# A change to a kernel

A Trainium2 kernel in raw Bass. Each change is traced through the code before it is run; then its result is given, and at the end why.

## The inputs

From the reference program:

~~~python
D_MODEL = 1024
BATCH = 1
SEQ = 512
DEPTH = 2
MIX_WIDTH = D_MODEL
PLE_DIM = 256
QBLOCK = 128
EPS = 1e-6
W_A = MIX_WIDTH // 4
POOL_WINDOWS = (2, 4, 8, 16)
N_POOL_GROUPS = 4
POOL_GC = W_A // N_POOL_GROUPS
W_B = MIX_WIDTH - W_A
DV_B = 128
H_B = W_B // DV_B
DK_B = DV_B // 2
B_ROT = DK_B // 4
ROPE_THETA = 500000.0
W_C = MIX_WIDTH // 2
DV_C = 128
H_C = W_C // DV_C
D_NOPE = 128
D_ROPE = 64
DQK_C = D_NOPE + D_ROPE
Q_LORA = 256
KV_LORA = 128
MLA_THETA = 10000.0
W_D = MIX_WIDTH - W_C
DK_D = 128
DV_D = 128
H_D = W_D // DV_D
CONV_K = 4
CHUNK = 64
CONV_CH = H_D * (2 * DK_D + DV_D)
EVEN_WIDTHS = (W_A, W_A, 2 * H_B * DK_B, 2 * H_B * DK_B, H_B * DV_B, W_B)
ODD_WIDTHS = (Q_LORA, KV_LORA, D_ROPE, W_C, CONV_CH, H_D, H_D, W_D)
N_MIXERS = 2
N_META = 16
BLOCK = 128
NEG_INF = -1e30
FOX_HEADS = 16
FOX_HEAD_DIM = D_MODEL // FOX_HEADS
FOX_IN = 3 * D_MODEL + FOX_HEADS
FOX_FORGET_BIAS = 2.0
HG_HEADS = 8
HG_KEY_DIM = 128
HG_VAL_DIM = D_MODEL // HG_HEADS
TOP_K = 2
def setup_inputs(seed=0):
    out = dict(first_inputs(seed))
    for name, value in second_inputs(seed + 1).items():
        if name != "x":
            out[name + "_2"] = value
    return out
def setup_inputs(seed=0):
    import zlib
    import numpy as np
    out = dict(_drawn_inputs(seed))
    spreads = {}
    factors = {'ev_pool_scale': 7.374,
     'ev_q_norm': 5.483,
     'ev_k_norm': 5.06,
     'ev_subln': 4.211,
     'od_q_a_norm': 8.0,
     'od_kv_a_norm': 8.0,
     'od_q_norm': 8.0,
     'od_k_norm': 8.0,
     'od_a_log': 2.766,
     'od_o_norm': 7.001,
     'meta_tokens_2': 3.446,
     'fox_norm_2': 6.846,
     'fox_b_f_2': 4.09,
     'fox_q_norm_2': 6.543,
     'fox_k_norm_2': 8.0,
     'hg_norm_2': 5.93,
     'hg_b_f_2': 29.049,
     'hg_lb_logits_2': 4.099,
     'hg_o_norm_2': 8.0,
     'moe_norm_2': 3.715,
     'moe_b_grp_2': 8.0,
     'moe_b_rt_2': 5.928}
    for name, (base, spread) in spreads.items():
        noise = np.random.default_rng([zlib.crc32(name.encode()), seed]).standard_normal(out[name].shape)
        drawn = base * np.exp(spread * noise) if base else spread * noise
        out[name] = jnp.asarray(drawn.astype(out[name].dtype))
    for name, factor in factors.items():
        out[name] = (out[name] * factor).astype(out[name].dtype)
    return out
~~~

## The kernel

This version passes the check below. Parts that the changes do not touch are left out, as marked.

~~~python
import math
import concourse.bass as bass
import numpy as np
from concourse import mybir
from collections import namedtuple
from contextlib import ExitStack
F32 = mybir.dt.float32
I32 = mybir.dt.int32
ALU = mybir.AluOpType
ACT = mybir.ActivationFunctionType
AX = mybir.AxisListType
P = 128
# ... lines 13 to 24 left out
HC, DNOPE, DROPE = 4, 128, 64
# ... lines 26 to 59 left out
    at, out = {}, []
    n = 0
    for k, v in c.items():
        at[k] = (n, v.shape[1])
# ... lines 64 to 69 left out
    def up(self, step=1):
        self.count += step
        return self.sem, step
    def at(self, n):
        return self.sem, self.base + n
# ... lines 75 to 85 left out
        self.small = sb("small", [P, 1024])
# ... lines 87 to 117 left out
    def take(self, *shape):
        n = int(np.prod(shape))
        ap = self.arena[:, self.top:self.top + n]
        self.top += n
        assert self.top <= self.arena_cols, (self.top, self.arena_cols)
        if len(shape) == 2:
            ap = ap.rearrange("p (a b) -> p a b", a=shape[0])
        if len(shape) == 3:
            ap = ap.rearrange("p (a b c) -> p a b c", a=shape[0], b=shape[1])
        return ap
# ... lines 128 to 266 left out
def inverse_root(g, pool, out, sums, scale, chain, done, times=None):
# ... lines 268 to 303 left out
def stage_out(g, tiles, chunks, ring_upto, src=None, scratch=None, ahead=None):
    nc = g.nc
    mark = g.top
    ready, copied, shared, added, summed, padded, parted, gathered, led = g.sig(
# ... lines 308 to 324 left out
    at = {job: i + 1 for i, job in enumerate(order)}
# ... lines 326 to 460 left out
def stage_ple(g, layer, chunks, proj_chunk, tiles, gain, ring_upto):
# ... lines 462 to 465 left out
    copied, taken, summed, weighted = g.sig("values_copied", "bank_read_by_vector", "block_sums_ready", "weight_sums_ready")
# ... lines 467 to 480 left out
    at = {job: i + 1 for i, job in enumerate(s for s in steps if s[0] in range(1, 8))}
# ... lines 482 to 490 left out
    with nc.Block() as block:
# ... lines 492 to 566 left out
        def _(act):
# ... lines 568 to 585 left out
            def scale(t):
# ... lines 587 to 590 left out
                nc.scalar.activation(rows[0:n, nth[t] % 2, :], g.h[0:n, t, :], ACT.Copy, scale=rs[0:n, nth[t]:nth[t] + 1]).then_inc(*scaled.up())
# ... lines 592 to 612 left out
        def _(dve):
# ... lines 614 to 632 left out
            def take(n, p):
                dve.wait_ge(*ready.at(at[n, p]))
                dve.wait_ge(*copied.at(p + 1))
                dst = value(p, {6: 3, 5: 7}.get(n, n))
                if n in (7, 3):
                    dve.wait_ge(*taken.at(taken_at[{7: 5, 3: 6}[n], p]))
                nc.vector.tensor_tensor(dst, dst if n in (7, 3) else first[:, p, :], where(n, p), ALU.add).then_inc(*taken.up())
# ... lines 640 to 700 left out
def stage_even_in(g, chunks, ring_upto):
# ... lines 702 to 719 left out
    copied, taken, widened = g.sig("values_copied", "values_taken", "block_sums_ready")
# ... lines 721 to 758 left out
    with nc.Block() as block:
        @block.tensor
        def _(pe):
            def turn(i):
                pe.wait_ge(*rotated.at(i + 1))
                if i >= 2:
                    pe.wait_ge(*placed.at(i - 1))
                for j in range(3):
                    last = nc.tensor.transpose(g.psum[:, 6 + i % 2, j * P:(j + 1) * P], qn[:, i % 2, j * P:(j + 1) * P], g.c("identity"))
                last.then_inc(*transposed.up())
            def product(m, n, p):
# ... lines 770 to 778 left out
                if n == 2:
                    pe.wait_ge(*copied.at(copied_at(m, p)))
# ... lines 781 to 853 left out
        def _(act):
# ... lines 855 to 863 left out
            def place(i):
                m, n, p = of_job[i]
                dst, half, t = (g.e_qT, g.e_kT)[m], C[n][1], tile_of(i)
                act.wait_ge(*transposed.at(i + 1))
                nc.scalar.activation(dst[:, 3 * half:3 * half + 3, (t - 1) * P:t * P], g.psum[:, 6 + i % 2, 0:384].rearrange("p (h n) -> p h n", h=3), ACT.Copy).then_inc(*placed.up())
            def copy(m, p):
# ... lines 870 to 874 left out
                for n in (7, 3, 4):
                    nc.scalar.activation(value(m, n, p), X(p), ACT.Copy).then_inc(*copied.up())
# ... lines 877 to 880 left out
            nc.scalar.activation(lam[:, 2:4], lam[:, 0:2], ACT.Exp).then_inc(*exp_out.up())
# ... lines 882 to 928 left out
        def _(dve):
# ... lines 930 to 963 left out
            def take(m, n, p):
                dst = value(m, {6: 3, 5: 7}.get(n, n), p)
                dve.wait_ge(*ready.at(made_at[m, n, p]))
                dve.wait_ge(*copied.at(copied_at(m, p)))
                if n in (7, 3):
                    dve.wait_ge(*taken.at(taken_at(m, {7: 5, 3: 6}[n], p)))
                v.tensor_tensor(dst, dst, where[n](p), ALU.add).then_inc(*taken.up())
# ... lines 971 to 975 left out
            def normalise(i):
                dve.wait_ge(*rooted.at(i + 1))
                if i >= 2:
                    dve.wait_ge(*transposed.at(i - 1))
                buf = heads(qn[:, i % 2, :])
                v.tensor_tensor(buf, heads(source(i)), ss[:, i % 2, :].unsqueeze(2).to_broadcast([P, 6, 64]), ALU.mult).then_inc(*freed_v.up())
                dve.wait_ge(*freed_v.last())
                v.tensor_tensor(buf, buf, gain[:, i // 8, :].unsqueeze(1).to_broadcast([P, 6, 64]), ALU.mult).then_inc(*normed.up())
# ... lines 984 to 991 left out
            v.tensor_copy(g.small[:, 896:1024], g.c("future")).then_inc(*masked.up())
# ... lines 993 to 1096 left out
class Pooling:
# ... lines 1098 to 1102 left out
        self.scale = g.take(2)
        self.s = g.take(2, 2, 16 + SEQ)
        self.factors = g.take(2, SEQ)
    def load(self, sp):
        a = self.g.a
        sp.dma_start(self.scale, a["ev_pool_scale"].rearrange("a (n p) -> p (a n)", p=P), allow_slow_non_contiguous=True).then_inc(*self.loaded.up(16))
# ... lines 1109 to 1146 left out
    def gate(self, dve):
        g = self.g
        for n in range(2):
            dve.wait_ge(*self.mixed.at(n + 1))
            g.nc.vector.scalar_tensor_tensor(g.hT[:, n, META:], g.psum[:, 5 + 2 * n, :], self.scale[:, n:n + 1], g.e_gate[:, n, :], ALU.mult, ALU.mult).then_inc(*self.done.up())
def stage_even_attention(g, ring_upto):
# ... lines 1153 to 1155 left out
    scored, peaked, expd, inverted, combined, turned, placed, mixed, taken, squared, rooted, rows_ready, rows_turned, rows_placed, chain, gchain, gated = g.sig(
# ... lines 1157 to 1160 left out
    peak, total, inv, coef = g.take(4, 2), g.take(4, 2), g.take(6, 2), g.take(4)
# ... lines 1162 to 1166 left out
    N = len(jobs)
    cw = lambda t: P * (t + 1)
    hv = lambda a: a.rearrange("p (h d) -> p h d", h=HB)
    mix_slot = lambda j: g.psum[:, 5 + j % 2, 0:P]
    with nc.Block() as block:
        @block.tensor
        def _(pe):
            def scores(j):
                t, h = jobs[j]
                if j >= 2:
                    pe.wait_ge(*peaked.at(2 * (j - 2) + 2))
                for m in range(2):
                    r = slice(64 * m, 64 * m + 64)
                    nc.tensor.matmul(g.psum[:, 2 * (j % 2) + m, 0:cw(t)], g.e_qT[r, h, t * P:(t + 1) * P], g.e_kT[r, h, 0:cw(t)], start=True, stop=True).then_inc(*scored.up())
            def turn(j):
                t, h = jobs[j]
                pe.wait_ge(*combined.at(j + 1))
                if j >= 1:
                    pe.wait_ge(*placed.at(j))
                for k in range(t + 1):
                    last = nc.tensor.transpose(g.psum[:, 4, k * P:(k + 1) * P], sc[:, j % 4, 0, k * P:(k + 1) * P], g.c("identity"))
                last.then_inc(*turned.up())
# ... lines 1189 to 1202 left out
            for j in range(N + 11):
                if j < N:
                    scores(j)
                if j == 3:
                    hold(g, g.psum[:, 7, :], 2)
                if 3 <= j < N + 3:
                    turn(j - 3)
                if 4 <= j < N + 4:
# ... lines 1211 to 1213 left out
                if j >= 14 and (j - 14) % HB in (0, 2):
                    if j == N + 8:
# ... lines 1216 to 1221 left out
        def _(act):
            for j in range(N + 6):
                if j < N:
                    t, h = jobs[j]
                    for m in range(2):
                        act.wait_ge(*peaked.at(2 * j + m + 1))
                        s = sc[:, j % 4, m, 0:cw(t)]
                        nc.scalar.activation(s, s, ACT.Exp, bias=peak[:, j % 4, m:m + 1], scale=-1.0, accum_out=total[:, j % 4, m:m + 1]).then_inc(*expd.up())
                if 1 <= j < N + 1:
                    second = sc[:, (j - 1) % 4, 1, 0:cw(jobs[j - 1][0])]
                    act.wait_ge(*inverted.at(j))
                    nc.scalar.activation(second, second, ACT.Copy, scale=coef[:, (j - 1) % 4:(j - 1) % 4 + 1]).then_inc(*weighted.up())
                if 3 <= j < N + 3:
                    w = cw(jobs[j - 3][0])
# ... lines 1236 to 1239 left out
                if j >= 6:
# ... lines 1241 to 1246 left out
                    nc.scalar.activation(osq[:, j % 2, :], o[t % 2][:, h * DVB:(h + 1) * DVB], ACT.Square, accum_out=so[:, t % 2, h:h + 1]).then_inc(*squared.up())
        @block.gpsimd
        def _(pool):
# ... lines 1250 to 1252 left out
            for j in range(N + 10):
                if j < N:
                    t, h = jobs[j]
                    pool.wait_ge(*weighted.at(j + 1))
                    a = sc[:, j % 4, 0, 0:cw(t)]
                    b = sc[:, j % 4, 1, 0:cw(t)]
# ... lines 1259 to 1265 left out
        def _(dve):
            v = nc.vector
            def peaks(j):
# ... lines 1269 to 1271 left out
                for m in range(2):
                    dve.wait_ge(*scored.at(2 * j + m + 1))
                    v.tensor_tensor_reduce(out=sc[:, j % 4, m, 0:cw(t)], in0=g.psum[:, 2 * (j % 2) + m, 0:cw(t)], in1=strip[:, SEQ - cw(t):], scale=1.0, scalar=3e38,
                                           op0=ALU.add, op1=ALU.min, accum_out=peak[:, j % 4, m:m + 1]).then_inc(*peaked.up())
            def invert(j):
                dve.wait_ge(*expd.at(2 * j + 2))
                v.reciprocal(inv[:, j % 6, :], total[:, j % 4, :]).then_inc(*chain.up())
                dve.wait_ge(*chain.last())
                v.scalar_tensor_tensor(coef[:, j % 4:j % 4 + 1], inv[:, j % 6, 1:2], lam[:, 0:1], total[:, j % 4, 0:1], ALU.mult, ALU.mult).then_inc(*inverted.up())
            def take(j):
                t, h = jobs[j]
                dve.wait_ge(*mixed.at(j + 1))
                if h == 0 and t >= 2:
                    dve.wait_ge(*rows_turned.at(2 * (t - 1)))
                v.tensor_scalar(o[t % 2][:, h * DVB:(h + 1) * DVB], mix_slot(j), inv[:, j % 6, 0:1], None, ALU.mult).then_inc(*taken.up())
# ... lines 1287 to 1293 left out
            def place_rows(t, half):
                dve.wait_ge(*rows_turned.at(2 * t + half + 1))
                v.tensor_copy(g.hT[:, 2 + 3 * half:5 + 3 * half, META + t * P:META + (t + 1) * P], g.psum[:, 7, 0:384].rearrange("p (c n) -> p c n", c=3)).then_inc(*rows_placed.up())
            pooling.gate(dve)
            for j in range(N + 12):
                if j < N:
                    peaks(j)
                if 1 <= j < N + 1:
                    invert(j - 1)
                if 5 <= j < N + 5:
                    take(j - 5)
                if j >= 13 and (j - 13) % HB == 0 and j < N + 10:
                    finish_rows((j - 13) // HB)
                if j >= 15 and (j - 15) % HB in (0, 2):
                    place_rows((j - 15) // HB, (j - 15) % HB // 2)
    g.top = mark
def plan_odd(g):
# ... lines 1311 to 1314 left out
    up = [g.plan(g.a["od_w_uq"][0], 2, HC * DQK), g.plan(g.a["od_w_ukv"][0], 1, 1024)]
# ... lines 1316 to 1318 left out
    chunks, up, out = plans
# ... lines 1320 to 1335 left out
def stage_odd_in(g, chunks, ring_upto):
# ... lines 1337 to 1357 left out
    made, copied, taken, widened, spread, tapped = g.sig("block_product_ready", "parts_placed", "values_taken", "block_sums_ready", "weight_sums_ready", "first_taps_ready")
# ... lines 1359 to 1381 left out
    with nc.Block() as block:
        @block.tensor
        def _(pe):
# ... lines 1385 to 1391 left out
            def block_product(n, i):
# ... lines 1393 to 1397 left out
                if n == 2:
                    pe.wait_ge(*copied.at(3 * i + 3))
# ... lines 1400 to 1426 left out
            def turn(t):
                pe.wait_ge(*low_scaled.at(2 * t))
                pe.wait_ge(*freed_v.at(3 + t))
                for k in range(3):
                    last = nc.tensor.transpose(g.psum[:, 3, k * P:(k + 1) * P], low[:, t - 1, k * P:(k + 1) * P], g.c("identity"))
                last.then_inc(*ready.up())
# ... lines 1433 to 1477 left out
        def _(act):
# ... lines 1479 to 1486 left out
            def copy(i):
                act.wait_ge(*made.at(made_at[1, i]))
                for n in (7, 3, 4):
                    nc.scalar.activation(spot(n, i), where(1, i), ACT.Copy).then_inc(*copied.up())
# ... lines 1491 to 1493 left out
            def tap(x):
# ... lines 1495 to 1498 left out
                nc.scalar.activation(acc[:, x % 2, :], g.o_conv[:, x, 1:1 + SEQ], ACT.Copy, scale=taps[:, x, 0:1]).then_inc(*tapped.up())
            act.wait_ge(*zeroed.at(1))
            act.wait_ge(*taps_in.at(16))
            for n, (t, part) in enumerate(low_parts):
                act.wait_ge(*freed_v.at(t + 1))
                nc.scalar.activation(junk[:, t, part], g.o_low[:, t, part], ACT.Square, accum_out=low_ss[:, n:n + 1]).then_inc(*low_sq.up())
# ... lines 1505 to 1511 left out
            nc.scalar.activation(tmp[:, 1, :], tmp[:, 1, :], ACT.Exp, scale=-1.0).then_inc(*exps.up())
            nc.scalar.activation(tmp[:, 2, 0:4], gate_in[:, 0, :], ACT.Exp).then_inc(*exps.up())
            act.wait_ge(*rooted.at(2))
            for n, (t, part) in enumerate(low_parts):
                nc.scalar.activation(low[:, t, part], g.o_low[:, t, part], ACT.Copy, scale=low_ss[:, n:n + 1]).then_inc(*low_scaled.up())
            act.wait_ge(*exp_in.at(2))
            nc.scalar.activation(tmp[:, 1, :], tmp[:, 1, :], ACT.Ln).then_inc(*logs.up())
            for i in range(QUADS):
# ... lines 1520 to 1530 left out
                if i == 2:
                    act.wait_ge(*cum_read.at(3))
                    nc.scalar.activation(g.o_decay, g.o_decay, ACT.Exp).then_inc(*decayed.up())
# ... lines 1534 to 1574 left out
        def _(dve):
# ... lines 1576 to 1604 left out
            def take(n, i):
                dst = spot({6: 3, 5: 7}.get(n, n), i)
                dve.wait_ge(*made.at(made_at[n, i]))
                dve.wait_ge(*copied.at(3 * i + 3))
                if n in (7, 3):
                    dve.wait_ge(*taken.at(taken_at({7: 5, 3: 6}[n], i)))
                v.tensor_tensor(dst, dst, where(n, i), ALU.add).then_inc(*taken.up())
# ... lines 1612 to 1665 left out
def stage_mla(g, up, gates, ring_upto):
    nc = g.nc
    g.m_qn, g.m_kn = g.take(HC, SEQ), g.take(HC, SEQ)
    g.m_qr, g.m_kr = g.take(HC, SEQ), g.take(HC, SEQ)
    spare = [g.ring[:, g.slots[n], :] for n in up]
    g.m_v = spare[1][:, 1024:1024 + 4 * HC * P].rearrange("p (t n) -> p t n", t=4)
    g.m_out = spare[0][:, 0:2048].rearrange("p (c n) -> p c n", c=4)
    mark = g.top
    ready, copied, values_out, squared, summed, rooted, normed, rotated, transposed, placed, chain, gchain, gains_in = g.sig(
        "product_ready", "heads_copied", "values_copied", "heads_squared", "heads_summed", "norm_ready", "heads_normed",
        "heads_rotated", "heads_transposed", "heads_placed", "vector_step", "gpsimd_step", "gains_loaded")
    scored, peaked, expd, map_turned, map_placed, mixed, rows_turned, rows_placed, inverted, taken, padded = g.sig(
        "scores_ready", "row_peaks", "probabilities", "maps_transposed", "first_map_placed",
        "mixed_ready", "rows_transposed", "rows_placed", "totals_inverted", "mixed_taken", "padding_zeroed")
    gain = [g.small[:, 320:512], g.take(DQK)]
    b = spare[0][:, 2560:2560 + 8 * DQK].rearrange("p (a h d) -> p a h d", a=4, h=2)
    gate_ready, gate_out = g.sig("gate_product_ready", "bank_read_by_scalar")
    gate_bank = lambda d: g.psum[:, 6 + d % 2, :]
# ... lines 1684 to 1690 stand in the diff
    o = g.take(2, 512)
# ... lines 1692 to 1699 stand in the diff
    score_bank = lambda j: g.psum[:, 2 + j % 2, 0:cw(jobs[j][0])]
    map_bank = lambda j: g.psum[:, 6 if small(j) else j % 2, :]
    value_bank = lambda j: g.psum[:, 7 if small(j) else 4 + j % 2, 0:P]
    rows_bank = lambda t: g.psum[:, (5, 6, 7, 6)[t], :]
    with nc.Block() as block:
        @block.tensor
        def _(pe):
            def product(i):
# ... lines 1708 to 1710 left out
                if i - 1 > 0:
                    pe.wait_ge(*copied.at(i - 1))
# ... lines 1713 to 1715 left out
                else:
                    if i - 8 - 1 > 0:
                        pe.wait_ge(*values_out.at(i - 8 - 1))
# ... lines 1719 to 1722 left out
            def turn(i):
                pe.wait_ge(*rotated.at(i + 1))
                if i > 1:
                    pe.wait_ge(*placed.at(2 * (i - 1)))
                for j in range(2):
                    nc.tensor.transpose(g.psum[:, 4 + i % 2, j * P:(j + 1) * P], b[:, i % 4, j, 0:128], g.c("identity"))
                    last = nc.tensor.transpose(g.psum[0:64, 4 + i % 2, 256 + j * P:256 + (j + 1) * P], b[:, i % 4, j, 128:DQK], g.c("identity"))
                last.then_inc(*transposed.up())
# ... lines 1731 to 1742 left out
            def scores(j):
                t, h = jobs[j]
                if j == 0:
                    pe.wait_ge(*padded.at(2))
                pe.wait_ge(*placed.at(2 * (9 + 2 * t + h // 2)))
                if j - 1 > 0:
                    pe.wait_ge(*peaked.at(j - 1))
                q = slice(t * P, (t + 1) * P)
                nc.tensor.matmul(score_bank(j), g.m_qn[:, h, q], g.m_kn[:, h, 0:cw(t)], start=True, stop=False)
                nc.tensor.matmul(score_bank(j), g.m_qr[:, h, q], g.m_kr[:, h, 0:cw(t)], start=False, stop=True).then_inc(*scored.up())
            def turn_map(j):
                t, h = jobs[j]
                pe.wait_ge(*expd.at(j + 1))
                if j == 0:
                    pe.wait_ge(*gate_out.at(3))
                if small(j) and j:
# ... lines 1759 to 1761 left out
                for k in range(t + 1):
                    last = nc.tensor.transpose(map_bank(j)[:, k * P:(k + 1) * P], pr[:, j % 2, k * P:(k + 1) * P], g.c("identity"))
                last.then_inc(*map_turned.up())
            def values(j):
                t, h = jobs[j]
                pe.wait_ge(*map_placed.at(j + 1))
                pe.wait_ge(*values_out.at(2 * t + h // 2 + 1))
                if j == 0:
                    pe.wait_ge(*gate_out.at(4))
                elif small(j):
# ... lines 1772 to 1777 left out
            def turn_rows(t):
                pe.wait_ge(*taken.at(HC * (t + 1)))
                if t == 0:
                    pe.wait_ge(*placed.at(2 * U))
                if t == 1:
                    pe.wait_ge(*map_placed.at(2 * HC))
                if t == 3:
                    pe.wait_ge(*rows_placed.at(2))
                for c in range(4):
# ... lines 1787 to 1795 stand in the diff
                    turn_rows(j // HC - 1)
            for i in range(U):
# ... lines 1798 to 1816 stand in the diff
        @block.sync
        def _(sp):
            sp.dma_start(gain[0], g.a["od_q_norm"].to_broadcast([P, DQK])).then_inc(*gains_in.up(16))
            sp.dma_start(gain[1], g.a["od_k_norm"].to_broadcast([P, DQK])).then_inc(*gains_in.up(16))
            g.feed(sp, ring_upto)
            gains = g.a["norm_gains"][:, 4 * KD:6 * KD].rearrange("p (k quarter) -> p k quarter", quarter=4)
            places = g.expert_gains.rearrange("p layer k j -> p (layer k) j")
# ... lines 1824 to 1827 left out
        def _(act):
            def square(i):
                act.wait_ge(*copied.at(i + 1))
# ... lines 1831 to 1833 left out
            def place(i):
                kind, t, half = units[i]
                cols = slice(t * P, (t + 1) * P)
                n_, r_ = (g.m_qn, g.m_qr) if kind == "q" else (g.m_kn, g.m_kr)
                act.wait_ge(*transposed.at(i + 1))
                nc.scalar.activation(n_[:, 2 * half:2 * half + 2, cols], g.psum[:, 4 + i % 2, 0:256].rearrange("p (h n) -> p h n", h=2), ACT.Copy).then_inc(*placed.up())
                nc.scalar.activation(r_[0:64, 2 * half:2 * half + 2, cols], g.psum[0:64, 4 + i % 2, 256:512].rearrange("p (h n) -> p h n", h=2), ACT.Copy).then_inc(*placed.up())
            def take_gate(d):
                act.wait_ge(*gate_ready.at(d + 1))
                nc.scalar.activation(g.o_cgate[:, d, :], gate_bank(d), ACT.Silu).then_inc(*gate_out.up())
# ... lines 1844 to 1852 stand in the diff
                if j - 1 > 0:
# ... lines 1854 to 1865 stand in the diff
                    take_gate(i // 4 - 1)
                square(i)
                if i >= 4:
                    place(i - 4)
                if i == 13:
# ... lines 1871 to 1880 stand in the diff
        def _(dve):
            v = nc.vector
            def copy(i):
                kind, t, half = units[i]
                buf, bank = b[:, i % 4, :, :], g.psum[:, i % 2, :]
                dve.wait_ge(*ready.at(i + 1))
                if i >= 4:
                    dve.wait_ge(*transposed.at(i - 3))
                if kind == "q":
                    v.tensor_copy(buf, bank[:, 0:384].rearrange("p (h d) -> p h d", h=2)).then_inc(*copied.up())
                else:
                    kv = bank.rearrange("p (h d) -> p h d", h=2)
                    v.tensor_copy(g.m_v[:, t, 256 * half:256 * half + 256].rearrange("p (h d) -> p h d", h=2), kv[:, :, 128:256]).then_inc(*values_out.up())
                    v.tensor_copy(buf[:, :, 128:DQK], g.o_low[:, t, 384:448].unsqueeze(1).to_broadcast([P, 2, 64])).then_inc(*chain.up())
                    dve.wait_ge(*chain.last())
                    v.tensor_copy(buf[:, :, 0:128], kv[:, :, 0:128]).then_inc(*copied.up())
# ... lines 1897 to 1899 left out
            def normalise(n):
                buf = b[:, n % 4, :, :]
                if n == 0:
                    dve.wait_ge(*gains_in.at(32))
                    v.tensor_scalar(gain[0], gain[0], -DQK ** -0.5, None, ALU.mult).then_inc(*chain.up())
                dve.wait_ge(*rooted.at(n + 1))
                v.tensor_tensor(buf, buf, ss[:, n % 4, :].unsqueeze(2).to_broadcast([P, 2, DQK]), ALU.mult).then_inc(*chain.up())
                dve.wait_ge(*chain.last())
                v.tensor_tensor(buf, buf, gain[0 if units[n][0] == "q" else 1].unsqueeze(1).to_broadcast([P, 2, DQK]), ALU.mult).then_inc(*normed.up())
            def peaks(j):
                t, h = jobs[j]
                q = peak[:, j % 2:j % 2 + 1]
                dve.wait_ge(*scored.at(j + 1))
                if j - 1 > 0:
                    dve.wait_ge(*map_turned.at(j - 1))
                v.tensor_tensor_reduce(out=pr[:, j % 2, 0:cw(t)], in0=score_bank(j), in1=strip[:, SEQ - cw(t):], scale=1.0, scalar=3e38,
                                       op0=ALU.add, op1=ALU.min, accum_out=q).then_inc(*peaked.up())
            def take(j):
                t, h = jobs[j]
# ... lines 1919 to 1925 stand in the diff
            def place_rows(t):
# ... lines 1927 to 1948 stand in the diff
        def _(pool):
            for rows in (g.m_qr, g.m_kr):
                nc.gpsimd.memset(rows[64:P, :, :], 0.0).then_inc(*padded.up())
            pool.wait_ge(*padded.at(2))
            for i in range(U + 1):
                if i < U:
# ... lines 1955 to 1963 left out
def stage_delta(g, gate_chunk, low_chunk, ring_upto):
# ... lines 1965 to 1980 left out
    LT, qkg, U = g.take(16, P), g.take(16, P), g.take(16, P)
# ... lines 1982 to 2012 left out
    with nc.Block() as block:
        @block.tensor
        def _(pe):
            mm, tr = nc.tensor.matmul, nc.tensor.transpose
            def turn(dst, f):
                for t in range(NCH):
                    last = tr(g.psum[:, dst, t * P:(t + 1) * P], g.o_conv[:, f, t * P:(t + 1) * P], g.c("identity"))
                last.then_inc(*turned.up())
# ... lines 2021 to 2064 left out
            def right(x, n):
                pe.wait_ge(*xs.at(nth(x, n)))
                for q in range(8):
# ... lines 2068 to 2073 left out
                    else:
                        if q == 0:
                            pe.wait_ge(*placed.at(2 * x + 2))
                        last = mm(blocks(other(x, n), 64)[0:64, q, :], lo[64:128, 8 * x + q, :], U[64:128, 8 * x + q, 64:128], start=True, stop=True)
# ... lines 2078 to 2092 left out
            def solve(n, x):
# ... lines 2094 to 2101 left out
                for h in (2 * x, 2 * x + 1):
                    last = mm(H4(g.psum[:, 6 + x, :])[:, h % 2, :], U[:, 4 * n + h, :], r[:, h, :] if n else vb[:, 0, h, :], start=True, stop=True)
# ... lines 2104 to 2198 left out
        def _(act):
            def gammas(n):
# ... lines 2201 to 2203 left out
                for h in range(HD):
                    nc.scalar.activation(gam[n % 2][:, h, :], pq(4 + n % 2)[:, h, :], ACT.Exp, bias=g.o_shift[:, n, h:h + 1]).then_inc(*exped.up())
# ... lines 2206 to 2221 left out
            def place(x):
                act.wait_ge(*us.at(nth(x, 4)))
                act.wait_ge(*zeroed.at(1))
                for i in range(4):
                    last = nc.scalar.activation(U[rows(i), eight(x), rows(i)], Uc[rows(i), eight(x), :], ACT.Copy)
                last.then_inc(*placed.up())
            def place_pairs(x):
                act.wait_ge(*u_prod.at(nth(x, 5)))
                for a in (0, 2):
                    last = nc.scalar.activation(U[rows(a), eight(x), rows(a + 1)], blocks(bank(x, 5), 32)[rows(a), :, :], ACT.Copy, scale=-1.0)
# ... lines 2232 to 2247 left out
            place(0)
# ... lines 2249 to 2251 left out
            place(1)
# ... lines 2253 to 2256 left out
            for n in range(NCH):
# ... lines 2258 to 2260 left out
                if n:
# ... lines 2262 to 2264 left out
                    for h in range(HD):
                        last = nc.scalar.activation(o[n % 2][:, h, :], pq(0)[:, h, :], ACT.Copy, scale=g.o_cq[:, n, h:h + 1])
# ... lines 2267 to 2270 left out
                for h in range(HD):
                    nc.scalar.activation(osq[:, h, :], o[n % 2][:, h, :], ACT.Square, accum_out=so[:, n % 2, h:h + 1]).then_inc(*squared.up())
# ... lines 2273 to 2278 left out
        def _(pool):
# ... lines 2280 to 2303 left out
            nc.gpsimd.memset(U, 0.0).then_inc(*zeroed.up())
# ... lines 2305 to 2320 left out
        def _(dve):
            v = nc.vector
            def scores(n):
                dve.wait_ge(*keyed.at(n + 1))
                dve.wait_ge(*exped.at(4 * n + 4))
                a = LT[:, 4 * n:4 * n + 4, :]
                v.tensor_tensor(a, gam[n % 2], pair(2 * (n % 2))[:, :, 1, :], ALU.mult).then_inc(*paired.up())
                v.tensor_tensor(qkg[:, 4 * n:4 * n + 4, :], gam[n % 2], pair(2 * (n % 2))[:, :, 0, :], ALU.mult).then_inc(*paired.up())
                dve.wait_ge(*paired.last())
                v.tensor_tensor(a, a, pq(6 + n % 2), ALU.mult).then_inc(*paired.up())
# ... lines 2331 to 2350 left out
            def right(x, n):
# ... lines 2352 to 2357 left out
                else:
                    dve.wait_ge(*zeroed.at(2))
                    v.tensor_scalar(U[0:64, eight(x), 64:128], blocks(other(x, n), 64)[0:64, :, :], -1.0, None, ALU.mult).then_inc(*us.up())
# ... lines 2361 to 2363 left out
            for n in range(NCH):
                scores(n)
# ... lines 2366 to 2435 left out
def stage_fox_in(g, forget, chunks, ring_upto):
# ... lines 2437 to 2455 left out
    copied, taken, widened = g.sig("values_copied", "values_taken", "block_sums_ready")
# ... lines 2457 to 2500 left out
    with nc.Block() as block:
        @block.tensor
        def _(pe):
            def turn(i):
                pe.wait_ge(*normed.at(i + 1))
                if i == 0:
                    pe.wait_ge(*gate.at(1))
                if i >= 2:
                    pe.wait_ge(*placed.at(i - 1))
                for j in range(size(i) // P):
                    last = nc.tensor.transpose(g.psum[:, 6 + i % 2, j * P:(j + 1) * P], qn[:, i % 2, j * P:(j + 1) * P], g.c("identity"))
                last.then_inc(*transposed.up())
# ... lines 2513 to 2518 left out
            def product(m, n, p):
                if n == 1 and m:
                    pe.wait_ge(*freed_v.at(job(m - 1, 2, p) + 1))
                if n == 2:
                    pe.wait_ge(*copied.at(copied_at(m, p)))
# ... lines 2524 to 2615 left out
        def _(act):
# ... lines 2617 to 2625 left out
            def place(i):
                dst, half, t = spot(i)
                a, n = NT[t]
                act.wait_ge(*transposed.at(i + 1))
                if t == 4:
                    n = dst.shape[2] - SEQ
                    src = g.psum[:, 6 + i % 2, 0:P].rearrange("p (h n) -> p h n", h=4)[:, :, 0:n]
                else:
                    src = g.psum[:, 6 + i % 2, :].rearrange("p (h n) -> p h n", h=4)
                nc.scalar.activation(dst[:, 4 * half:4 * half + 4, a:a + n], src, ACT.Copy).then_inc(*placed.up())
            def copy(m, p):
                act.wait_ge(*ready.at(made_at[m, 1, p]))
                for n in (7, 3, 4):
# ... lines 2639 to 2643 left out
                    nc.scalar.activation(value(m, n, p), X(p), ACT.Copy).then_inc(*copied.up())
# ... lines 2645 to 2651 left out
            nc.scalar.activation(ones, ones, ACT.Exp, scale=-1.0).then_inc(*achain.up())
# ... lines 2653 to 2688 left out
        def _(pool):
            nc.gpsimd.memset(few[:, :, 16:], 0.0).then_inc(*padded.up())
            nc.gpsimd.tensor_copy(few[:, :, 0:16], g.hT[:, :, SEQ:]).then_inc(*padded.up())
            nc.gpsimd.memset(g.small[:, 896:1024], 0.0).then_inc(*padded.up())
# ... lines 2693 to 2697 left out
        def _(dve):
# ... lines 2699 to 2739 left out
            def take(m, n, p):
                dst = value(m, {6: 3, 5: 7}.get(n, n), p)
                dve.wait_ge(*ready.at(made_at[m, n, p]))
                dve.wait_ge(*copied.at(copied_at(m, p)))
                if n in (7, 3):
                    dve.wait_ge(*taken.at(taken_at(m, {7: 5, 3: 6}[n], p)))
                v.tensor_tensor(dst, dst, where[n](p), ALU.add).then_inc(*taken.up())
# ... lines 2747 to 2752 left out
            def normalise(i):
                w, n = size(i), size(i) // FD
                dve.wait_ge(*rooted.at(i + 1))
                if i >= 2:
                    dve.wait_ge(*transposed.at(i - 1))
                buf = heads(qn[:, i % 2, 0:w])
                v.tensor_tensor(buf, heads(normed_from(i)), ss[:, i % 2, 0:n].unsqueeze(2).to_broadcast([P, n, FD]), ALU.mult).then_inc(*freed_v.up())
                dve.wait_ge(*freed_v.last())
                v.tensor_tensor(buf, buf, gain[:, i // 10, :].unsqueeze(1).to_broadcast([P, n, FD]), ALU.mult).then_inc(*normed.up())
# ... lines 2762 to 2844 left out
def stage_fox_attention(g):
    nc = g.nc
    mark = g.top
    masked, diagonal, scored, peaked, expd, inverted, normed, turned, placed_a, placed_b, mixed, evicted = g.sig(
# ... lines 2849 to 2855 left out
    peak, total = g.take(4, 2), g.take(4, 2)
# ... lines 2857 to 2859 left out
    N = len(jobs)
    cw = lambda t: P * (t + 1)
# ... lines 2862 to 2865 left out
    with nc.Block() as block:
        @block.tensor
        def _(pe):
            mm, tr = nc.tensor.matmul, nc.tensor.transpose
            def scores(j):
# ... lines 2871 to 2885 left out
                for m in range(2):
                    r = slice(64 * m, 64 * m + 64)
                    mm(bank(m)[:, 0:cw(t)], g.f_qT[r, p, t * P:(t + 1) * P], g.f_kT[r, p, 0:cw(t)], start=True, stop=True).then_inc(*scored.up())
# ... lines 2889 to 2943 left out
            pe.wait_ge(*placed_a.at(N))
# ... lines 2945 to 2957 left out
        def _(act):
            for j in range(N + 3):
                if j < N:
                    kind, p, t = jobs[j]
                    if kind == "tail":
                        act.wait_ge(*peaked.at(2 * j + 2))
                        nc.scalar.activation(wide(j), wide(j), ACT.Exp, bias=peak[:, j % 4, 0:1], scale=-1.0, accum_out=total[:, j % 4, 0:1]).then_inc(*expd.up(2))
                    else:
                        for m in range(2):
                            act.wait_ge(*peaked.at(2 * j + m + 1))
                            s = sc[:, j % 4, m, 0:cw(t)]
                            nc.scalar.activation(s, s, ACT.Exp, bias=peak[:, j % 4, m:m + 1], scale=-1.0, accum_out=total[:, j % 4, m:m + 1]).then_inc(*expd.up())
# ... lines 2970 to 2976 left out
                if 1 <= j <= PAIRS:
# ... lines 2978 to 2980 left out
                    nc.scalar.activation(s, s, ACT.Copy, scale=total[:, (j - 1) % 4, 1:2]).then_inc(*second_normed.up())
        @block.gpsimd
        def _(pool):
            for j, (kind, p, t) in enumerate(jobs):
                pool.wait_ge(*inverted.at(j + 1))
                if kind == "tail":
                    nc.gpsimd.tensor_scalar(wide(j), wide(j), total[:, j % 4, 0:1], None, ALU.mult).then_inc(*normed.up())
                else:
                    s = sc[:, j % 4, 0, 0:cw(t)]
                    nc.gpsimd.tensor_scalar(s, s, total[:, j % 4, 0:1], None, ALU.mult).then_inc(*normed.up())
        @block.vector
        def _(dve):
            v = nc.vector
            def peaks(j):
# ... lines 2995 to 2998 left out
                if kind == "tail":
# ... lines 3000 to 3003 left out
                    v.tensor_tensor_reduce(out=wide(j), in0=flat(j), in1=row, scale=1.0, scalar=3e38, op0=ALU.add, op1=ALU.min, accum_out=peak[:, j % 4, 0:1]).then_inc(*peaked.up(2))
                    return
                dve.wait_ge(*diagonal.at(j + 1))
                for m in range(2):
                    dve.wait_ge(*scored.at(2 * j + m + 1))
                    v.tensor_tensor_reduce(out=sc[:, j % 4, m, 0:cw(t)], in0=g.psum[:, 2 * (j % 2) + m, 0:cw(t)], in1=g.f_row[:, 2 * (p % 2) + m, 0:cw(t)], scale=1.0, scalar=3e38,
                                           op0=ALU.add, op1=ALU.min, accum_out=peak[:, j % 4, m:m + 1]).then_inc(*peaked.up())
# ... lines 3011 to 3018 left out
            def invert(j):
                s = total[:, j % 4, 0:1] if jobs[j][0] == "tail" else total[:, j % 4, :]
                dve.wait_ge(*expd.at(2 * j + 2))
                v.reciprocal(s, s).then_inc(*inverted.up())
            def place(j):
                kind, p, t = jobs[j]
                dve.wait_ge(*turned.at(2 * j + 2))
                if j >= 2:
                    dve.wait_ge(*mixed.at(j - 1))
                if kind == "tail":
                    v.tensor_copy(pT[0:16, j % 2, 1, 0:P], g.psum[0:16, 5, 0:P]).then_inc(*placed_b.up())
                else:
                    v.tensor_copy(pT[:, j % 2, 1, 0:cw(t)], g.psum[:, 5, 0:cw(t)]).then_inc(*placed_b.up())
# ... lines 3032 to 3060 left out
        self.up = [a, b, two_slots(0), two_slots(2)] if layer else [two_slots(0), a, b, two_slots(2)]
# ... lines 3062 to 3091 left out
class Router:
# ... lines 3093 to 3095 left out
        self.bias = g.take(GROUPS + NEXP)
        self.gain = g.expert_gains[:, layer]
        self.loaded = g.sig("router_loaded")
    def load(self, sp):
        w, bias, a, n = self.w, self.bias, self.a, self.layer
# ... lines 3101 to 3137 left out
def stage_route(g, tiles, keep, router, weights, gw, dest, slot, over):
# ... lines 3139 to 3147 left out
    w, bias = router.w, router.bias
# ... lines 3149 to 3184 left out
        def turn(i):
            n = TILES[tiles[i]][1]
            if i >= 2:
                pe.wait_ge(*moved.at(2 * (i - 1)))
            rows = g.h[0:n, tiles[i], :].rearrange("p (k r j) -> p k j r", k=2, j=4)
            for c in range(KD):
                last = nc.tensor.transpose(g.psum[:, 2 * (i % 2) + c // 4, (c % 4) * P:(c % 4) * P + n], rows[:, c // 4, c % 4, :], g.c("identity")[0:n, 0:n])
            last.then_inc(*transposed.up())
# ... lines 3193 to 3226 left out
        nc.tensor.matmul(C_by_expert, g.c("before"), by_expert, start=True, stop=False)
# ... lines 3228 to 3238 left out
        def take(side):
            act.wait_ge(*ready.at(T - 1 + side))
            cols, src = sides[side]
            nc.scalar.activation(turned_logits[part[1], cols, :], src[part[1], :, :], ACT.Copy).then_inc(*taken_a.up())
# ... lines 3243 to 3290 left out
        def take(side):
            dve.wait_ge(*ready.at(T - 1 + side))
            cols, src = sides[side]
            dve.wait_ge(*blank.at(2))
            v.tensor_copy(turned_logits[part[0], cols, :], src[part[0], :, :]).then_inc(*taken_v.up())
# ... lines 3296 to 3398 left out
def stage_experts(g, layer, tiles, keep, gw, dest, slot, over, weights, gains, route, finish):
# ... lines 3400 to 3411 left out
    up, down = weights.up, weights.down
# ... lines 3413 to 3442 left out
    def place(a):
        return nc.vector.tensor_tensor(xT[:, a, :, :], g.psum[:, a, :].rearrange("p (k r) -> p k r", k=4), gain[:, 4 * a:4 * a + 4].unsqueeze(2).to_broadcast([P, 4, P]), ALU.mult)
# ... lines 3445 to 3485 left out
    done, ma, oh, up_l, down_l, tu, rp, ur, si, ga, hT_, ps, pr, tv = g.over_sems
# ... lines 3487 to 3807 left out
def finish_norm(g, tiles, gain, ring_upto, weights):
# ... lines 3809 to 3835 left out
    def scalar(act):
# ... lines 3837 to 3842 left out
        def scale(i):
# ... lines 3844 to 3910 left out
def stage_hg(g, chunks, out):
# ... lines 3912 to 3921 left out
    made, copied, taken, widened = g.sig("block_product_ready", "values_copied", "values_taken", "block_sums_ready")
# ... lines 3923 to 3975 left out
    pieces = {}
    for it, more in dense.items():
        pieces[it] = [(len(units) + i, k) for i in range(len(more)) for k in range(KD)]
# ... lines 3979 to 4004 left out
    with nc.Block() as block:
# ... lines 4006 to 4348 left out
        def _(dve):
# ... lines 4350 to 4396 left out
            def normalise(h):
                dve.wait_ge(*rooted.at(h + 1))
                if h >= 2:
                    dve.wait_ge(*fin.at(h - 1))
                v.tensor_tensor(four(on[:, h % 2, :]), four(bank(7)), so[:, h % 2, :].unsqueeze(2).to_broadcast([P, 4, P]), ALU.mult).then_inc(*normed.up())
# ... lines 4402 to 4426 left out
            def take(n, i):
                r, half = {6: (0, 1), 5: (1, 1), 7: (1, 1), 3: (0, 1), 4: (1, 0)}[n]
                dst = spot(i, r, half)
                dve.wait_ge(*made.at(made_at[n, i]))
                dve.wait_ge(*copied.at(i + 1))
                if n in (7, 3):
                    dve.wait_ge(*taken.at(taken_at({7: 5, 3: 6}[n], i)))
                v.tensor_tensor(dst, dst if n in (7, 3) else first[:, i % 3, :], where(n, i), ALU.add).then_inc(*taken.up())
# ... lines 4435 to 4551 left out
    at, constants = host_constants()
# ... lines 4553 to 4569 left out
~~~

## The check

Each version is built for the chip and then run in the instruction-level simulator with its race detector on. The run must end, and the outputs must be finite and agree with the reference within bounds. A version can fail by a data race, a semaphore race, a deadlock, NaN or inf, wrong values, a read of memory that it has not written, or a refusal by the build. The simulator fills memory that was never written with NaN and refuses most reads of bytes that still belong to an earlier tile. The race detector takes semaphore waits and drains, with what follows from them, as order. Queue order serves between TensorE's matmuls and transposes, except in the row-tile case below; on another engine it does not order a compute instruction's write after an earlier compute instruction's read, whatever the distance. It also counts as data races, when nothing orders them, two engines on one PSUM bank and 32-partition quadrant, reads included; two matmuls from different row tiles of one tiling mode into one bank and quadrant; and two Pool instructions in which different Q7 cores both read or both write the same 16 partitions, the cores being counted from each operand's start partition. A wait on an engine's compute instruction covers its earlier compute instructions. Most reads of SBUF or PSUM bytes last written under another tensor's name are refused, padding included.

## Change 1, to the kernel above

~~~diff
--- before.py
+++ after.py
@@ -1684,7 +1684,7 @@
     sq = g.take(2, 2, DQK)
     ss = g.take(4, 2)
     rope = g.take(4, 64)
-    peak, total = g.take(2), g.take(2)
+    peak, total = g.take(2), g.take(4)
     strip = g.small[:, 512:1024]
     pr = g.m_low[:, 0:2, :]
     pT = g.o_low.rearrange("p t n -> p (t n)")[:, 0:1024].rearrange("p (a n) -> p a n", a=2)
@@ -1692,8 +1692,8 @@
     cw = lambda t: P * (t + 1)
     units = [("q", t, half) for t in range(4) for half in range(2)] + [("k", t, half) for t in range(4) for half in range(2)]
     U = len(units)
-    pieces = {i: range(2 * i, 2 * i + 2) for i in range(12)}
-    pieces[12], pieces[13] = range(24, 28), range(28, 32)
+    pieces = {i: range(2 * i, 2 * i + 2) if i < 8 else range(3 * i - 8, 3 * i - 5) for i in range(12)}
+    pieces[12], pieces[13] = range(28, 30), range(30, 32)
     jobs = [(t, h) for t in range(4) for h in range(HC)]
     N = len(jobs)
     small = lambda j: jobs[j][0] < 2
@@ -1787,9 +1787,12 @@
                     last = nc.tensor.transpose(rows_bank(t)[:, c * P:(c + 1) * P], o[:, t % 2, c * P:(c + 1) * P], g.c("identity"))
                 last.then_inc(*rows_turned.up())
             def attend(j):
-                if j + 1 < N:
-                    scores(j + 1)
+                if j == 8:
+                    pe.wait_ge(*copied.at(U))
+                    pe.wait_ge(*values_out.at(8))
                 turn_map(j)
+                if j + 2 < N:
+                    scores(j + 2)
                 if j:
                     values(j - 1)
                 if j % HC == 2 and j > HC:
@@ -1798,19 +1801,20 @@
                 product(i)
                 for n in pieces.get(i, ()):
                     gate_piece(n)
-                if i == 13:
-                    scores(0)
-                if i >= 14:
-                    attend(i - 14)
                 if i >= 3:
                     turn(i - 3)
-            for i in range(U - 3, U):
-                attend(i - 11)
-                turn(i)
-            for j in range(5, N):
-                if j == 8:
-                    pe.wait_ge(*copied.at(U))
-                    pe.wait_ge(*values_out.at(8))
+                if i in (13, 14):
+                    scores(i - 13)
+            attend(0)
+            attend(1)
+            turn(U - 3)
+            attend(2)
+            attend(3)
+            turn(U - 2)
+            attend(4)
+            attend(5)
+            turn(U - 1)
+            for j in range(6, N):
                 attend(j)
             values(N - 1)
             turn_rows(3)
@@ -1844,9 +1848,9 @@
             def exponentials(j):
                 t, h = jobs[j]
                 act.wait_ge(*peaked.at(j + 1))
-                if j - 1 > 0:
-                    act.wait_ge(*taken.at(j - 1))
-                nc.scalar.activation(pr[:, j % 2, 0:cw(t)], pr[:, j % 2, 0:cw(t)], ACT.Exp, bias=peak[:, j % 2:j % 2 + 1], scale=-1.0, accum_out=total[:, j % 2:j % 2 + 1]).then_inc(*expd.up())
+                if j >= 4:
+                    act.wait_ge(*taken.at(j - 3))
+                nc.scalar.activation(pr[:, j % 2, 0:cw(t)], pr[:, j % 2, 0:cw(t)], ACT.Exp, bias=peak[:, j % 2:j % 2 + 1], scale=-1.0, accum_out=total[:, j % 4:j % 4 + 1]).then_inc(*expd.up())
             def copy_map(j):
                 t, h = jobs[j]
                 act.wait_ge(*map_turned.at(j + 1))
@@ -1854,12 +1858,8 @@
                     act.wait_ge(*mixed.at(j - 1))
                 nc.scalar.activation(pT[:, j % 2, 0:cw(t)], map_bank(j)[:, 0:cw(t)], ACT.Copy).then_inc(*map_placed.up())
             def attend(j):
-                if small(j):
-                    if j:
-                        copy_map(j - 1)
-                    exponentials(j)
-                else:
-                    exponentials(j)
+                exponentials(j)
+                if j:
                     copy_map(j - 1)
             for i in range(U):
                 if i in (4, 8, 12):
@@ -1871,10 +1871,16 @@
                     take_gate(3)
                 if i >= 14:
                     attend(i - 14)
-            for i in range(U - 4, U):
-                place(i)
-                attend(i - 10)
-            for j in range(6, N):
+            place(U - 4)
+            attend(2)
+            place(U - 3)
+            attend(3)
+            attend(4)
+            place(U - 2)
+            attend(5)
+            attend(6)
+            place(U - 1)
+            for j in range(7, N):
                 attend(j)
             copy_map(N - 1)
         @block.vector
@@ -1919,7 +1925,7 @@
                 dve.wait_ge(*mixed.at(j + 1))
                 if h == 0 and t >= 2:
                     dve.wait_ge(*rows_turned.at(t - 1))
-                w = total[:, j % 2:j % 2 + 1]
+                w = total[:, j % 4:j % 4 + 1]
                 v.reciprocal(w, w).then_inc(*inverted.up())
                 dve.wait_ge(*inverted.last())
                 v.scalar_tensor_tensor(o[:, t % 2, h * P:(h + 1) * P], value_bank(j), w, g.o_cgate[:, t, h * P:(h + 1) * P], ALU.mult, ALU.mult).then_inc(*taken.up())
@@ -1927,22 +1933,27 @@
                 dve.wait_ge(*rows_turned.at(t + 1))
                 v.tensor_copy(g.m_out[:, :, t * P:(t + 1) * P], rows_bank(t).rearrange("p (c n) -> p c n", c=4)).then_inc(*rows_placed.up())
             def attend(j):
-                if j % HC == 3 and j > HC:
-                    place_rows(j // HC - 1)
                 if j < N:
                     peaks(j)
-                if j >= 2:
-                    take(j - 2)
-            for i in range(U + 2):
+                if j % HC == 0 and j > HC:
+                    place_rows(j // HC - 2)
+                if j >= 3:
+                    take(j - 3)
+            for i in range(U + 1):
+                if i == 14:
+                    attend(0)
                 if i < U:
                     copy(i)
-                if 1 <= i <= U:
+                if i >= 15:
+                    attend(i - 14)
+                if i:
                     total_squares(i - 1)
                 if i >= 2:
                     normalise(i - 2)
-                if i >= 14:
-                    attend(i - 14)
-            for j in range(4, N + 2):
+            attend(3)
+            attend(4)
+            normalise(U - 1)
+            for j in range(5, N + 3):
                 attend(j)
             place_rows(3)
         @block.gpsimd
~~~

### Trace

1. Hunks in order.
- `total` grows from 2 to 4 columns.
- `pieces` runs three gate pieces per unit for i = 8..11 and two each at 12 and 13.
- PE `attend` becomes `turn_map(j)`, `scores(j + 2)`, `values(j - 1)`. The `copied.at(U)` and `values_out.at(8)` waits move inside it at j == 8.
- The PE outer schedule issues `scores(0)` and `scores(1)` at i = 13 and 14, then mixes attends 0..5 with turns 13..15.
- ACT `exponentials` uses `total[:, j % 4]` and waits `taken.at(j - 3)`. `copy_map(j - 1)` now always follows it.
- ACT tail: the places are interleaved differently.
- DVE `take` reads `total[:, j % 4]`, lags by 3, and `place_rows` moves one attend later. `peaks(0)` precedes `copy(14)`.

2. Pieces. i = 0..7 gives 0..15; i = 8 gives 16..18, 9 gives 19..21, 10 gives 22..24, 11 gives 25..27; then 28,29 and 30,31. All 32 appear once, in order. If a gate is eight pieces, gate 3 opens with piece 24 at PE i = 10, in bank 7, after gate 1. The body of `gate_piece` is left out. The release it needs is `gate_out` 2, from `take_gate(1)` at ACT i = 8, which needs piece 15 at PE i = 7. No cycle. `take_gate(2)` at ACT i = 12 and `take_gate(3)` at i = 13 find pieces 23 and 31 at PE i = 10 and 13.

3. Score banks 2 and 3. Does `scores(j + 2)` overwrite a bank still being read? `scores(2)` waits `peaked.at(1)`, which is `peaks(0)`; `scores(15)` waits `peaked.at(14)`, which is `peaks(13)`. `scores(1)` takes fresh bank 3. The wait at(j - 1) fits a distance of two.
Placement: `scores(0)` and `scores(1)` need placed 18, from `place(8)` at ACT i = 12. `scores(2)` needs 20, `scores(4)` 22, `scores(6)` 24, `scores(8)` 26, `scores(12)` 30 and `scores(14)` 32.

4. `pr` and `peak` have two slots. `peaks(2)` waits `map_turned.at(1)`; `turn_map(0)` waited `expd.at(1)`, so `exponentials(0)` has read both slot 0 of `peak` and `pr`. The same holds for every j. `pr` lies on `m_low` 0:2; `peaks(0)` follows `scores(0)` at PE i = 13, past all q products. Does k product 14 or 15 read those rows? KV_LORA is 128, one block against two for Q_LORA; the product lines are left out, but the old code also ran `peaks(0)` with product(15) still to come, so the printed lines show no new exposure beyond product(14), of the same kind.

5. `total`. `exponentials(4)` writes column 0 after `taken.at(1)`, i.e. `take(0)`; `exponentials(15)` writes column 3 after `taken.at(12)`, i.e. `take(11)`. j = 0..3 use distinct columns. `take(j)` reads after `mixed.at(j + 1)`, which follows map_placed, map_turned and expd of j. Closed. Growth is 8 bytes per partition.

6. Does the weaker `taken` wait expose the value banks? Formerly `values(j)`, issued after `turn_map(j + 1)`, inherited `taken.at(j)` through expd. Now it inherits only `taken.at(j - 2)`. Bank 7 for small j needs `take(j - 1)`; banks 4 and 5 need `take(j - 2)`, that is taken j - 1. The branch `elif small(j):` exists, but its body and whatever follows it are left out. The branch sits beside `gate_out.at(4)`, so it guards bank 7; the six missing lines hold room for a wait in each case. The printed code shows no missing wait, but this stays the least certain spot.

7. Map banks. Small maps share bank 6. `copy_map(j - 1)` now follows `exponentials(j)`, so expd no longer implies it; the `if small(j) and j:` branch has its body left out, and a bank-6 wait is its evident purpose. For j >= 10, `values(j - 2)` in the previous PE attend waited `map_placed.at(j - 1)`, and PE queue order carries that. `turn_map(8)` and later use banks 0 and 1 after `copied.at(16)` and `values_out.at(8)`, issued just before. Closed for the large ones.
`pT`: `copy_map(j)` waits `mixed.at(j - 1)`, unchanged. It lies on `o_low`: columns 384:448 and 832:896 are read by copies 8..11, already before `peaks(0)` on DVE; t = 2 and 3 begin at 1280 and 1728, beyond 1024.

8. Deadlock, first trips. DVE i = 14: `peaks(0)` needs `scores(0)` at PE i = 13, after turn(10); rotated 11 needs `normalise(10)` at DVE i = 12. It does not need copy(14). `scores(1)` at PE i = 14 needs turn(11), normalised at DVE i = 13. DVE i = 15: `peaks(1)`. PE turn(12) needs `normalise(12)` from DVE i = 14 and place(10), which ACT does before `exponentials(0)`.
PE attend(0): expd 1, then `scores(2)`. DVE i = 16: `peaks(2)` wants `scores(2)` and map_turned 1, both there. ACT `copy_map(0)` follows `exponentials(1)`, whose `peaks(1)` is done.
turn(13) wants place(11), at ACT i = 15, and `normalise(13)` at DVE i = 15. ACT place(13) follows attend(2), which needs PE attend(1) at most. turn(14), after PE attend(3), wants `normalise(14)` (DVE i = 16) and place(12). DVE attend(4) needs PE attend(2), then `normalise(15)`. turn(15), after PE attend(5), wants place(13); ACT place(15) follows ACT attend(6), which needs map_turned 6 from PE attend(5). Closed.

9. Deadlock, middle. Take bank waits as strict as `taken.at(j)` in `values(j)`. PE attend(j) issues `values(j - 1)`, wanting `take(j - 2)` in DVE attend(j + 1), behind `peaks(j + 1)`. That needs `scores(j + 1)` and `turn_map(j - 1)`, both in PE attend(j - 1). The extra score lead matches the extra take lag.
`exponentials(j)` wants `take(j - 4)` in DVE attend(j - 1). No cycle.

10. Rows. `turn_rows(0)` at PE attend(6) wants taken 4 (DVE attend(6)) and placed 32. `place_rows(0)` is in DVE attend(8). Bank 5 is next written by `values(9)`; taken 8 is `take(7)` in DVE attend(10), after `place_rows(0)`, so a taken wait covers it. `turn_rows(1)` at PE attend(10) wants taken 8 and map_placed 8; `place_rows(1)` is at DVE attend(12), `place_rows(2)` at 16. `turn_rows(3)` waits `rows_placed.at(2)` for bank 6. `take(8)` waits rows_turned 1 and `take(12)` rows_turned 2. The last DVE attend is 18, giving `take(15)`, then `place_rows(3)`.

11. Counts: DVE attends 0, 1, 2 in the loop, then 3, 4, 5..18. ACT attends 0, 1, then 2..15, `copy_map(15)`. PE attends 0..15. Places 12..15 and turns 13..15 occur once.

12. Every printed chain closes. The riskiest accesses are the PSUM writes of `values(j)`, which lost transitive cover; the `small(j)` branches beside them suggest direct waits. The new `total` slots are closed by `taken.at(j - 3)`. The forecast is a pass, with a data race on a value bank as the remaining risk.

Verdict before the run: it passes the check (chance of passing: 80 in 100).

### Result

The version passed the check. It also gave the right result on a Trainium2 chip.

## Why change 1 passed

A near version deadlocked:

~~~text
DeadlockException: Deadlock detected!
simulate(): machine quiescent with 7 timeline(s) still parked — deadlock:
  Core 0: ACT waits for PE, PE waits for PL, PL waits for ACT.
  The program has branches, so an instruction said to be still to come may never run.
  Core 0: ACT is stuck at I-4493 (Activation, kernel.py:1843): heads_transposed (Sem130) is 55 and must be >= 56. PE I-4170 (Matmult, kernel.py:1729) would add 1, but comes 13 instructions after I-4153, where PE is stuck; 34 more instructions would add to it.
[cut]
~~~

From that version to this one:

~~~diff
--- before.py
+++ after.py
@@ -1872,8 +1872,14 @@
                 if i >= 14:
                     attend(i - 14)
-            for i in range(U - 4, U):
-                place(i)
-                attend(i - 10)
-            for j in range(6, N):
+            place(U - 4)
+            attend(2)
+            place(U - 3)
+            attend(3)
+            attend(4)
+            place(U - 2)
+            attend(5)
+            attend(6)
+            place(U - 1)
+            for j in range(7, N):
                 attend(j)
             copy_map(N - 1)
~~~

The easiest place to break was the ACT tail, where the last `place` calls interleave with `attend`. PE now runs `attend(4)`, `attend(5)`, then `turn(U - 1)`. `place(U - 1)` waits `transposed.at(i + 1)` with i = 15, so it needs `turn(15)`. Before that, `turn_map(5)` waits `expd.at(j + 1)`, which is 6, raised by `exponentials(5)`; `values(4)` also needs `copy_map(4)`. Both belong to ACT `attend(5)`.

The near version looped `place(i)` then `attend(i - 10)`, putting `place(15)` before `attend(5)`. Its message has ACT at `heads_transposed` 55 of 56, with PE stuck 13 instructions before the one that would add 1. That distance fits `turn_map(5)`, the likely wait. The message routes the cycle through PL; that link is not explained by the printed lines, perhaps because of a reused semaphore.

The passing version issues `attend(5)` and `attend(6)` before `place(U - 1)`. `attend(6)` needs `scores(6)` and `turn_map(4)` from PE `attend(4)`, `turn_map(5)` from PE `attend(5)`, `values(3)` from PE `attend(4)` for the `mixed.at(j - 1)` wait of `copy_map(5)`, and `take(2)`, whose product PE issues in `attend(3)`. None needs `turn(15)`. The deciding rule comes from the code: a wait on an in-order queue must not stand ahead of work its producer needs. The message shows its ACT half, the wait for a `turn` that PE has not reached; the PE half is read from the code.

The trace in hindsight. The forecast was right. Step 8 decided it: "ACT place(15) follows ACT attend(6), which needs map_turned 6 from PE attend(5)" is exactly the order the near version lacked. It did not spell out that `turn_map(5)` needs `exponentials(5)`, but it placed the call correctly. Steps 2, 4, 6, 7 and 10 leaned on left-out lines: the gate release, the `m_low` readers in the products, and the waits inside the `small(j)` branches and their alternatives. The pass with the race detector settles for the simulator that the value, map and row banks are ordered; it does not show by which lines. The separate chip run gave the right result.

To carry over. When one engine's tail is re-interleaved, recheck the partner engine's tail: each ACT `place(i)` must come after every ACT `attend` that PE needs before it reaches `turn(i)`.
